# A change to a kernel

A Trainium2 kernel in Tile. Each change is traced through the code before it is run; then its result is given, and at the end why.

## The inputs

From the reference program:

~~~python
D_MODEL = 1024
BATCH = 1
SEQ = 1024
DEPTH = 1
D_MIX = D_MODEL
SB_HEAD_DIM = 64
SB_WIDTH = D_MIX // 2
SB_HEADS = SB_WIDTH // SB_HEAD_DIM
GDN_HEAD_DIM = 128
GDN_WIDTH = D_MIX - SB_WIDTH
GDN_HEADS = GDN_WIDTH // GDN_HEAD_DIM
CONV_WIDTH = 4
CHUNK = 64
BLOCK_Q = 128
EPS = 1e-6
IN_SPLITS = (SB_WIDTH, SB_WIDTH, SB_WIDTH, SB_WIDTH,
             GDN_WIDTH, GDN_WIDTH, GDN_WIDTH, GDN_WIDTH,
             GDN_HEADS, GDN_HEADS)
D_IN = sum(IN_SPLITS)
kernel_name = "hybrid_stickbreak_gated_deltanet_block"
_drawn_inputs = setup_inputs
def setup_inputs(seed: int = 0) -> dict:
    key = jax.random.key(seed)
    ks = jax.random.split(key, 10)
    f32 = jnp.float32
    x = jax.random.normal(ks[0], (BATCH, SEQ, D_MODEL), f32)
    norm1_w = 1.0 + 0.02 * jax.random.normal(ks[1], (DEPTH, D_MODEL), f32)
    w_in = jax.random.normal(ks[2], (DEPTH, D_MODEL, D_IN), f32) * D_MODEL ** -0.5
    sb_norm_w = 1.0 + 0.02 * jax.random.normal(ks[3], (DEPTH, SB_HEAD_DIM), f32)
    gdn_conv_w = jax.random.normal(ks[4], (DEPTH, CONV_WIDTH, 3 * GDN_WIDTH), f32) * CONV_WIDTH ** -0.5
    gdn_A_log = jnp.log(jax.random.uniform(ks[5], (DEPTH, GDN_HEADS), f32, 1.0, 16.0))
    dt = jnp.exp(jax.random.uniform(ks[6], (DEPTH, GDN_HEADS), f32, float(np.log(1e-3)), float(np.log(1e-1))))
    gdn_dt_bias = dt + jnp.log(-jnp.expm1(-dt))
    gdn_norm_w = 1.0 + 0.02 * jax.random.normal(ks[7], (DEPTH, GDN_HEAD_DIM), f32)
    w_out = jax.random.normal(ks[8], (DEPTH, D_MIX, D_MODEL), f32) * D_MIX ** -0.5
    final_norm_w = 1.0 + 0.02 * jax.random.normal(ks[9], (D_MODEL,), f32)
    return {"x": x, "norm1_w": norm1_w, "w_in": w_in, "sb_norm_w": sb_norm_w,
            "gdn_conv_w": gdn_conv_w, "gdn_A_log": gdn_A_log, "gdn_dt_bias": gdn_dt_bias,
            "gdn_norm_w": gdn_norm_w, "w_out": w_out, "final_norm_w": final_norm_w}
def setup_inputs(seed=0):
    import zlib
    import numpy as np
    out = dict(_drawn_inputs(seed))
    spreads = {}
    factors = {'norm1_w': 3.154, 'sb_norm_w': 6.45, 'gdn_norm_w': 7.69, 'final_norm_w': 2.846}
    for name, (base, spread) in spreads.items():
        noise = np.random.default_rng([zlib.crc32(name.encode()), seed]).standard_normal(out[name].shape)
        drawn = base * np.exp(spread * noise) if base else spread * noise
        out[name] = __import__('jax').numpy.asarray(drawn.astype(out[name].dtype))
    for name, factor in factors.items():
        out[name] = (out[name] * factor).astype(out[name].dtype)
    return out
~~~

## The kernel

This version passes the check below. Parts that the changes do not touch are left out, as marked.

~~~python
import heapq
from contextlib import ExitStack
import numpy as np
import concourse.bass as bass
import concourse.tile as tile
from concourse import mybir
from concourse.masks import make_identity
F32 = mybir.dt.float32
F32R = mybir.dt.float32r
I32 = mybir.dt.int32
AF = mybir.ActivationFunctionType
ALU = mybir.AluOpType
AX = mybir.AxisListType
P = 128
T = 1024
D = 1024
NB = T // P
NK = D // P
SBH = 8
SBD = 64
GH = 4
EPS = 1e-6
ORDER = "v0 k0 G0 v1 k1 G1 k2 G2 G3 k3 z0 z1 z2 z3 z4 z5 z6 z7".split()
WINDOWS = 6
OUT_WEIGHTS, DELTA, WEIGHTS, BANK, WINDOW, OUTPUT, RESULT, DECAYS = -1, 0, 2, 5, 10, 12, 20, 25
SAME = 130
HOPS = {"A": 145, "G": 75, "P": 197, "V": 130, "S": 900}
TO_PE = 70
PORT = 60
def _rsqrt(V, pool, y, a, n, tag):
    u = pool.tile([P, n], F32, tag=tag, name=tag) if pool else tag
    V.tensor_scalar(y.bitcast(I32), a.bitcast(I32), -0.5, float(0x5F3759DF), ALU.mult, ALU.add)
    for _ in range(3):
        V.scalar_tensor_tensor(u, y, -0.5, y, ALU.mult, ALU.mult)
        V.tensor_tensor(u, u, a, ALU.mult)
        r = V.scalar_tensor_tensor(y, u, 1.5, y, ALU.add, ALU.mult)
    return r
def _rsqrt1(V, y, a, h, u):
    V.tensor_scalar(y.bitcast(I32), a.bitcast(I32), -0.5, float(0x5F3759DF), ALU.mult, ALU.add)
    V.tensor_scalar(h, a, -0.5, None, ALU.mult)
    for _ in range(3):
        V.scalar_tensor_tensor(u, y, h, y, ALU.mult, ALU.mult)
        V.scalar_tensor_tensor(y, u, 1.5, y, ALU.add, ALU.mult)
class Op:
    def __init__(self, eng, ins, cost, prio, seq, table):
        self.eng, self.ins, self.cost, self.prio, self.seq, self.table = eng, ins, cost, prio, seq, table
        self.waits, self.ready, self.end, self.users, self.followers, self.begun = 0, 0.0, None, [], [], False
        self.port = False
class Region:
    def __init__(self, shape, space, before):
        self.free = int(np.prod(shape[1:]))
        self.space = space
        n = 1 if space == bass.MemoryType.PSUM else 4 * self.free if space == "SB" else -(-self.free * shape[0] // 16)
        self.writer = np.full(n, -1, np.int64)
        self.mark = np.zeros(n, bool)
        self.reads, self.ops, self.before, self.prev = [], [], before, None
# ... lines 57 to 72 left out
    def idle(self, now):
        return all(o.end is not None and o.end <= now for o in self.ops)
class Pool:
    def __init__(self, ck, pool, space="SB", before=()):
        self.ck, self.pool, self.space, self.before = ck, pool, space, list(before)
        self.slots, self.all, self.last = {}, [], {}
    def tile(self, shape, dtype, name, tag=None, bufs=1, turn=False):
        if tag is None:
            t = self.pool.tile(shape, dtype, name=name)
        else:
            t = self.pool.tile(shape, dtype, tag=tag, bufs=bufs, name=name)
        key = tag or name
        slots = self.slots.setdefault(key, [])
        before = list(self.before)
        if len(slots) == bufs:
            old = slots[0] if turn else next((r for r in slots if r.idle(self.ck.now)), slots[0])
            slots.remove(old)
            before += old.ops
        r = Region(shape, self.space, before)
        r.prev = self.last.get(key)
        self.last[key] = r
        slots.append(r)
        self.all.append(r)
        self.ck.regions[t.tensor.name] = r
        return t
    def room(self, tag, bufs):
        slots = self.slots.get(tag, ())
        return len(slots) < bufs or any(r.idle(self.ck.now) for r in slots)
    def ops(self):
        return [o for r in self.all for o in r.ops]
class Model:
    def __init__(self, engines):
        self.now, self.events, self.seq = 0.0, [], 0
        self.regions = {}
        self.heads = {e: [] for e in "VAGS"}
        self.busy = {e: False for e in "VAGS"}
        self.order = {e: [] for e in "VAGS"}
        self.pe, self.pe_busy, self.pe_began, self.table, self.dma = [], False, 0.0, None, 0.0
        self.prio, self.pe_rows = 0, 128
        self.held = {"V": 0.0, "G": 0.0}
        for e, real in engines.items():
            setattr(self, e, Recorder(self, e, real))
    def at(self, t, f, *args):
        self.seq += 1
        heapq.heappush(self.events, (t, self.seq, f, args))
    def advance(self):
        t, _, f, args = heapq.heappop(self.events)
        self.now = max(self.now, t)
        f(*args)
# ... lines 122 to 180 left out
    def hop(self, d, op):
        return SAME if d.eng == op.eng != "S" else HOPS[d.eng] + (TO_PE if op.eng == "P" else 0)
    def begin(self, op):
        op.begun = True
        for u in op.followers:
            self.wake(u, self.now)
    def wake(self, u, t):
        u.waits -= 1
        u.ready = max(u.ready, t)
        if not u.waits:
            if u.eng != "P":
                self.at(max(self.now, u.ready), self.arrive, u)
            elif u is self.pe[0]:
                self.pull()
    def finish(self, op):
        op.end = self.now
        for u in op.users:
            self.wake(u, op.end + self.hop(op, u))
        self.at(op.end + HOPS[op.eng] + TO_PE, lambda: None)
    def arrive(self, op):
        heapq.heappush(self.heads[op.eng], (op.prio, op.seq, op))
        if not self.busy[op.eng]:
            self.start(op.eng)
# ... lines 204 to 207 left out
        self.busy[eng] = True
# ... lines 209 to 224 left out
    def done(self, op):
        self.busy[op.eng] = False
        if op.eng != "S":
            self.finish(op)
        self.start(op.eng)
    def pull(self):
        if self.pe and not self.pe_busy and not self.pe[0].waits:
            op = self.pe[0]
            self.pe_busy = True
            self.begin(op)
            at = max(self.now, op.ready, self.pe_began + op.load)
            self.pe_began = at
            if op.rows != self.pe_rows:
                at += 150
                self.pe_rows = op.rows
            self.at(at + op.cost, self.pe_done)
    def pe_done(self):
        op = self.pe.pop(0)
        self.pe_busy = False
        self.finish(op)
        self.pull()
def rows(ap):
    return next(n for n in (32, 64, 128) if ap.shape[0] <= n)
class Recorder:
    def __init__(self, model, eng, real):
        self.model, self.eng, self.real = model, eng, real
    def __getattr__(self, name):
        f = getattr(self.real, name)
        def call(*args, **kw):
            ins = f(*args, **kw).ins
            aps = [x for x in (*args[1:], *kw.values()) if isinstance(x, bass.AP)]
            outs = [args[0]]
            if "accum_out" in kw:
                outs.append(kw["accum_out"])
                aps = [x for x in aps if x is not kw["accum_out"]]
            table = kw.get("func", args[2] if len(args) > 2 else None) if name == "activation" else None
            table = table if table in (AF.Exp, AF.Sigmoid) else None
            op = self.model.record(self.eng, ins, outs, aps, cost(self.eng, name, args, kw), table)
            op.port = shares(self.eng, name, outs, aps)
            return op
        return call
def shares(eng, name, outs, inputs):
    n = sum(ap.space != bass.MemoryType.PSUM and np.prod(ap.shape[1:]) > 1 for ap in inputs)
    if eng == "V" and name in ("tensor_scalar", "tensor_copy") and outs[0].space != bass.MemoryType.PSUM and outs[0].shape[-1] % 2 == 0:
        n += 1
    return eng == "G" and n > 0 or eng == "V" and n > 1
def contiguous(ap):
    n = 1
    for s, m in ap.ap[::-1][:-1] if ap.space != bass.MemoryType.DRAM else ap.ap[::-1]:
        if s != n and m > 1:
            break
        n *= m
    return 4 * n
# ... lines 278 to 306 left out
    def __init__(self, gen, prio, other):
        self.gen, self.prio, self.other = gen, prio, other
        self.waits, self.gate = [], None
    def ready(self, ck):
        if self.gate and not self.gate():
            return False
        return all(o.end is not None and o.end + HOPS[o.eng] + TO_PE <= ck.now for o in self.waits)
# ... lines 314 to 340 left out
def block(tc, xT_d, x_d, n1_d, wE_d, wQ_d, wC_d, conv_d, alog_d, dtb_d, mixw_d, wo_d, fnw_d, out_d):
    nc = tc.nc
    ck = Model({"V": nc.vector, "A": nc.scalar, "G": nc.gpsimd, "P": nc.tensor, "S": nc.sync})
    V, A, G, TE, S = ck.V, ck.A, ck.G, ck.P, ck.S
    with ExitStack() as top:
        top.enter_context(tc.manual_schedule(engines={mybir.EngineType.PE}))
        def open_pool(name, space="SB", ctx=top, before=(), **kw):
            if space != "SB":
                kw["space"] = getattr(bass.MemoryType, space)
            return Pool(ck, ctx.enter_context(tc.tile_pool(name=name, bufs=1, **kw)), space, before)
        cst = open_pool("cst")
        dr = open_pool("dr", bass.MemoryType.DRAM)
        ps = open_pool("ps", bass.MemoryType.PSUM)
        def pst(tag, bufs):
            return ps.tile([P, 512], F32, tag=tag, bufs=bufs, name=tag)
        pp = lambda: pst("pp", 2)
        pc = lambda: pst("pc", 1)
        pz = lambda: pst("pz", 4)
        po = lambda: pst("po", 1)
        step = cst.tile([P, 512], F32, name="step")
        ident = step[:, 384:512]
        sel = cst.tile([P, P], F32, name="sel")
# ... lines 363 to 365 left out
        rbc = cst.tile([P, T], F32, name="rbc")
# ... lines 367 to 369 left out
        sst, rst, ust = [cst.tile([P, 16], F32, name=n) for n in ("sst", "rst", "ust")]
        V.memset(step[:, 0:384], 0.0)
        rsg = cst.tile([P, GH, NB], F32, name="rsg")
        ssg = cst.tile([P, GH, NB], F32, name="ssg")
        rk = cst.tile([P, GH, NB], F32, name="rk")
        rq = cst.tile([P, GH, NB], F32, name="rq")
        ssq = cst.tile([P, GH, NB], F32, name="ssq")
        gsc = {n: cst.tile([P, GH, NB], F32, name=n) for n in ("beta", "cum", "eg", "neg", "egl", "kd")}
        qk_s = dr.tile([8, 2, P, T], F32R, name="qk_s")
        v_s = dr.tile([NB, P, SBH, 2, SBD], F32R, name="v_s")
        gate_s = dr.tile([NK, P, T], F32, name="gate_s")
        o_s = dr.tile([4, P, T], F32, name="o_s")
        ss_s = dr.tile([4, 4, 2, 256], F32, name="ss_s")
        rs_s = dr.tile([4, 4, 2, 256], F32, name="rs_s")
        og_s = dr.tile([NB, P, GH, P], F32, name="og_s")
        cum_s = dr.tile([2, GH, NB, P], F32, name="cum_s")
        dt_s = dr.tile([GH, 2, P, 4, P], F32, name="dt_s")
        xd0 = dr.tile([32, 32], F32, name="xd0")
# ... lines 388 to 391 left out
        xh = px.tile([P, NK, T], F32R, name="xh")
        xl = px.tile([P, NK, T], F32R, name="xl")
        s0_ctx = top.enter_context(ExitStack())
        s0 = open_pool("s0", ctx=s0_ctx)
        class Columns:
            def __init__(self, e):
                self.e, self.raw, self.hl = e, [], []
            def load(self):
                ck.prio, prio = WEIGHTS, ck.prio
                for u in range(2):
                    r = pr.tile([P, 512], F32, tag="wer", bufs=2, name="wer")
                    S.dma_start(r, wE_d[self.e, :, u * 512:u * 512 + 512])
                    self.raw.append(r)
                ck.prio = prio
            def split(self):
                ck.prio, prio = WEIGHTS, ck.prio
                r = self.raw[len(self.hl)]
                h = pr.tile([P, 4, P], F32R, tag="weh", bufs=3, name="weh")
                l = pr.tile([P, 4, P], F32R, tag="wel", bufs=3, name="wel")
                hf = h.rearrange("p k e -> p (k e)")
                A.activation(hf, r, AF.Copy)
                G.tensor_tensor(l.rearrange("p k e -> p (k e)"), r, hf.bitcast(F32), ALU.subtract)
                self.hl.append((h, l))
                ck.prio = prio
        def mm3(out, lh, ll, rh, rl, start, stop):
            TE.matmul(out, lh, rh, start=start, stop=False)
            TE.matmul(out, lh, rl, start=False, stop=False)
            TE.matmul(out, ll, rh, start=False, stop=stop)
        def q_evac(pt, i, half):
            t = s0.tile([P, 2, 512], F32, tag="xr", bufs=8, name="xq")
            hi, lo = t[:, 0, :], t[:, 1, :]
            A.activation(hi.bitcast(F32R), pt, AF.Copy)
            V.tensor_tensor(lo.bitcast(F32R), pt, hi, ALU.subtract)
            S.dma_start(qk_s[i, :, :, half * 512:(half + 1) * 512].rearrange("a p t -> p a t").bitcast(F32), t)
        chl = []
        for tag, bufs in (("kh", 1), ("kl", 1), ("q2", 1), ("v2a", 2), ("v2a", 2), ("cc", 2), ("cc", 2), ("sg7", 1)):
            chl.append(at_.tile([P, 2, 520], F32R, tag=tag, bufs=bufs, name="chl"))
        sm = at_.tile([P, 768], F32, tag="sg5", name="sm")
        ones, triu = [sm[:, i * P:(i + 1) * P] for i in range(2)]
        ga = sm[:, 384:448].rearrange("p (b e) -> p b e", e=8)
        xg, ab, ug, y1, y2, hn = [sm[:, 448 + 32 * i:480 + 32 * i].rearrange("p (h c) -> p h c", h=GH) for i in range(6)]
# ... lines 433 to 436 left out
        for k in range(NK):
            w = s0.tile([P, 512], F32, tag="wcr", bufs=6, name="wq")
            wh = s0.tile([P, 512], F32R, tag="wqh", bufs=2, name="wqh")
            wl = s0.tile([P, 512], F32R, tag="wql", bufs=2, name="wql")
            xr = s0.tile([P, T], F32, tag="xr", bufs=8, name="xr")
# ... lines 442 to 458 left out
        for b in range(NB):
            xr = s0.tile([P, T], F32, tag="xr", bufs=8, name="xr")
            S.dma_start(xr, x_d[b * P:(b + 1) * P, :])
            A.activation(xr, xr, AF.Square, accum_out=ssx[:, b:b + 1])
            wc = s0.tile([P, 520], F32, tag="wcr", bufs=6, name="wcr")
            S.dma_start(wc, wC_d[:, b, :])
            A.activation(chl[b][:, 0, :], wc, AF.Copy)
            V.tensor_tensor(chl[b][:, 1, :], wc, chl[b][:, 0, :].bitcast(F32), ALU.subtract)
        S.dma_start(conv, conv_d)
        S.dma_start(mixw, mixw_d)
# ... lines 469 to 474 left out
        def first(f, *args, **kw):
            ck.prio, prio = BANK, ck.prio
            f(*args, **kw)
            ck.prio = prio
        def v_evac(pt, b, col, h0):
            src = pt[:, col:col + 256].rearrange("p (h d) -> p h d", d=SBD)
            v2 = at_.tile([P, 4, 2, SBD], F32R, tag=("al", "ah")[b % 2], bufs=2, name="v2e")
            A.activation(v2[:, :, 0, :], src, AF.Copy, scale=rstd[:, b:b + 1])
            V.scalar_tensor_tensor(v2[:, :, 1, :], src, rstd[:, b:b + 1], v2[:, :, 0, :].bitcast(F32), ALU.mult, ALU.subtract)
            S.dma_start(v_s[b, :, h0:h0 + 4, :, :].bitcast(F32), v2.bitcast(F32))
        V.memset(ones, 1.0)
        G.affine_select(triu, ones, pattern=[[1, P]], compare_op=ALU.is_ge, fill=0.0, base=0, channel_multiplier=-1)
        def diagonal(dgp, g):
            dg = dgp[:, g % 2].rearrange("p (b t) -> p b t", b=2)
            V.tensor_tensor(dg, ident.unsqueeze(1).to_broadcast([P, 2, P]),
                            rstd[:, 2 * g:2 * g + 2].unsqueeze(2).to_broadcast([P, 2, P]), ALU.mult)
            return dg
        def row_scale(half, dgs):
            rp = pz()
            for g, dg in enumerate(dgs):
                TE.matmul(rp[:, 256 * g:256 * g + 256], ones, dg.rearrange("p b t -> p (b t)"), start=True, stop=True)
            V.tensor_copy(rbc[:, 512 * half:512 * half + 512], rp)
# ... lines 497 to 499 left out
        gd = open_pool("gd", ctx=gdn_ctx, before=s0.ops())
        xinv = [gd.tile([P, 4, P], F32, name=f"xinv{i}") for i in range(2)]
        w64 = gd.tile([64, 4, 64], F32, name="w64")
        edge = gd.tile([P, 3], F32, name="edge")
        for t in (*xinv, w64):
            G.memset(t, 0.0)
        flags = {}
        gst = {}
        busy = {**{f"w{b}": 0 for b in range(NB)}, "T": 0, "al": 0, "po": 0, "inv": 0}
        def values(part):
            cs = slice(264 * part, 264 + 256 * part)
            n = 264 - 8 * part
            for b in range(NB):
                if part == 0 and 4 < b < 7:
                    row_scale(b - 5, dgs)
                if part == 0 and 4 <= b < 6:
                    dgp = at_.tile([P, 2, 256], F32, tag="sg3", name="dg")
                    dgs = [diagonal(dgp, 2 * (b - 4) + g) for g in range(2)]
                yield lambda: ps.room("pp", 2)
                bs = slice(b * P, (b + 1) * P)
                pt = pp()
                for k in range(NK):
                    mm3(pt[:, 0:n], xh[:, k, bs], xl[:, k, bs], chl[k][:, 0, cs], chl[k][:, 1, cs], k == 0, k == NK - 1)
                    if k % 2 and k < NK - 1:
                        yield
                if part == 0:
                    V.tensor_scalar(ga[:, b, :], pt[:, 0:8], rstd[:, b:b + 1], None, ALU.mult)
                v_evac(pt, b, 8 - 8 * part, 4 * part)
                yield
            flags[f"v{part}"] = True
            if part == 1:
                yield lambda: "dec" in flags
                flags["sp"] = True
        def decays(me):
            n32 = GH * NB
            V.tensor_tensor(xg, ga[:, :, 4:8].rearrange("p c h -> p h c"), dtb.unsqueeze(2).to_broadcast([P, GH, NB]), ALU.add)
            V.scalar_tensor_tensor(ab, xg, -1.0, xg, ALU.mult, ALU.max)
            A.activation(ug, ab, AF.Exp, scale=-1.0)
            A.activation(ea, alog, AF.Exp)
            V.tensor_scalar(y1, ug, 2.0, None, ALU.add)
            V.reciprocal(y1, y1)
            V.tensor_tensor(y1, y1, ug, ALU.mult)
            V.tensor_tensor(y2, y1, y1, ALU.mult)
            V.tensor_scalar(hn, y2, 1.0 / 17.0, 1.0 / 15.0, ALU.mult, ALU.add)
            for c in (13.0, 11.0, 9.0, 7.0, 5.0, 3.0, 1.0):
                V.tensor_tensor(hn, hn, y2, ALU.mult)
# ... lines 546 to 568 left out
            cs = at_.tile([P, 2 * P], F32, tag="al", bufs=2, name="cs")
# ... lines 570 to 573 left out
            for h in range(GH):
                for g in range(2):
                    hc = slice(4 * g, 4 * g + 4)
                    dt = gd.tile([P, 4, P], F32, tag="dt", bufs=4, turn=True, name="dt")
# ... lines 578 to 586 left out
        def k_evac(i):
            def evac(pt, half):
                hs = slice(half * 512, (half + 1) * 512)
                lo = pr.tile([P, 512], F32R, tag="kt", bufs=2, name="kt")
                kt = lo.bitcast(F32)
                first(V.tensor_tensor, kt, pt, rbc[:, hs], ALU.mult)
                hi = pr.tile([P, 512], F32R, tag="sqh", bufs=1, name="sqh")
                A.activation(hi, kt, AF.Copy)
                G.tensor_tensor(lo, kt, hi.bitcast(F32), ALU.subtract)
                S.dma_start(qk_s[4 + i, 0, :, hs].bitcast(F32), hi.bitcast(F32))
                return S.dma_start(qk_s[4 + i, 1, :, hs].bitcast(F32), lo.bitcast(F32))
            return evac
        gate7 = []
        def z_evac(i):
            n = (i + 4) % NK
            def evac(pt, half):
                hs = slice(half * 512, (half + 1) * 512)
                zt = pr.tile([P, 512], F32, tag="kt", bufs=2, name="zt")
                first(V.tensor_tensor, zt, pt, rbc[:, hs], ALU.mult)
                zs = pr.tile([P, 512], F32, tag="sqh", bufs=1, name="zs")
                A.activation(zs, zt, AF.Sigmoid)
                r = G.tensor_tensor(zt, zt, zs, ALU.mult)
                if i == NK - 1:
                    gate7.append(zt)
                    return r
                return S.dma_start(gate_s[n, :, hs], zt)
            return evac
        def g_evac(h, kind):
            if kind == 1:
                gst[h] = dict(kq=[])
            if kind == 2:
                gst[h]["vt"] = gd.tile([P, NB, P], F32, tag="vt", name="vt")
            wv = conv[:, 4 * kind + h, :]
            def evac(pt, half):
                pre = gd.tile([P, 515], F32, tag="pre", bufs=2, name="pre")
# ... lines 622 to 632 left out
                if kind == 1:
                    gst[h]["kq"].append(gd.tile([P, 4, 2, P], F32, tag="kq", bufs=5, name="kq"))
# ... lines 635 to 642 left out
        def projections():
# ... lines 644 to 650 left out
            def take():
# ... lines 652 to 664 left out
                return None
            def split(nxt, n):
                while nxt and nxt[1] and len(nxt[1].hl) < n:
                    nxt[1].split()
# ... lines 669 to 712 left out
        def until(name):
            yield lambda: name in flags
            yield flags[name]
        def delta_pre():
            yield lambda: "v0" in flags
            yield from decays(pre)
            for h in range(GH):
                yield from until(f"G{h}1")
                yield lambda: h < 2 or f"c{2 * h - 3}" in flags
                yield from gdn_norms(h)
                for g in range(2):
                    u = 2 * h + g
                    yield lambda: u < 4 or f"i{u - 4}" in flags
                    yield from gdn_pre(h, g)
        def delta_late():
            for h in range(GH):
                yield from until(f"G{h}0")
                yield lambda: f"p{2 * h}" in flags
                yield from query_norms(h)
                for g in range(2):
                    u = 2 * h + g
                    yield from until(f"G{h}2" if g else f"G{h}2.0")
                    yield lambda: f"p{u}" in flags and (u < 2 or f"c{u - 2}" in flags)
                    yield from gdn_late(h, g)
            fl = lambda t: t.rearrange("p h c -> p (h c)")
            V.tensor_scalar(fl(ssq), fl(ssq), EPS, None, ALU.add)
            _rsqrt(V, gd, fl(rq), fl(ssq), GH * NB, "rru")
            flags["rq"] = True
        def delta_blocks():
            for h in range(GH):
                yield from gdn_blocks(h)
                flags[f"b{h}"] = True
        def delta_solve():
            for h in range(GH):
                for g in range(2):
                    yield lambda: f"b{h}" in flags
                    yield from gdn_inv(h, g)
                    flags[f"i{2 * h + g}"] = True
        def delta_scan():
            for h in range(GH):
                for g in range(2):
                    u = 2 * h + g
                    yield lambda: f"i{u}" in flags
                    yield from until(f"q{u}")
                    yield from gdn_chain(h, g)
                    flags[f"c{u}"] = True
            yield lambda: "rq" in flags
            t0 = gd.tile([P, GH, NB], F32, tag="yt", name="t0")
            V.tensor_tensor(t0, rq, rq, ALU.mult)
            V.scalar_tensor_tensor(ssg, ssg, 1.0 / (P * P), t0, ALU.mult, ALU.mult)
            V.tensor_scalar(ssg, ssg, EPS, None, ALU.add)
            fl = lambda t: t.rearrange("p h c -> p (h c)")
            _rsqrt(V, gd, fl(t0), fl(ssg), GH * NB, "tm")
            V.scalar_tensor_tensor(rsg, rq, P ** -0.5, t0, ALU.mult, ALU.mult)
            flags["g"] = True
        def gdn_norms(h):
            ss = gd.tile([P, NB], F32, tag="ss", name="ss")
            kns = []
            for g in range(2):
                kns.append(gd.tile([P, 4, P], F32, tag="kn", bufs=4, turn=True, name="kn"))
                tp = pz()
                for j in range(4):
                    TE.transpose(tp[:, j * P:(j + 1) * P], gst[h]["kq"][g][:, j, 0, :], ident)
                A.activation(kns[g].rearrange("p c d -> p (c d)"), tp, AF.Copy)
                for j in range(4):
                    js = tp[:, j * P:(j + 1) * P]
# ... lines 779 to 783 left out
            r2b = gd.tile([P, NB], F32, tag="r2b", bufs=2, turn=True, name="r2b")
            V.tensor_tensor(r2b, rr, rr, ALU.mult)
            V.tensor_tensor(r2b, r2b, gsc["beta"][:, h], ALU.mult)
            mr2b = gd.tile([P, NB], F32, tag="mr2b", name="mr2b")
            r = V.tensor_scalar(mr2b, r2b, -1.0, None, ALU.mult)
            nk = gd.tile([P, NB], F32, tag="nk", bufs=2, turn=True, name="nk")
            V.tensor_tensor(nk, ss, rr, ALU.mult)
            r2k = gd.tile([P, NB], F32, tag="r2k", bufs=2, turn=True, name="r2k")
            V.tensor_tensor(r2k, r2b, gsc["kd"][:, h], ALU.mult)
            for g in range(2):
                cs = slice(4 * g, 4 * g + 4)
                gst[h, g] = dict(kn=kns[g], r2b=r2b[:, cs], mr2b=mr2b[:, cs], nk=nk[:, cs], r2k=r2k[:, cs])
            yield r
        def query_norms(h):
            for g in range(2):
                tp = pz()
                for j in range(4):
                    TE.transpose(tp[:, j * P:(j + 1) * P], gst[h]["kq"][g][:, j, 1, :], ident)
                for j in range(4):
                    js = tp[:, j * P:(j + 1) * P]
                    A.activation(js, js, AF.Square, accum_out=ssq[:, h, 4 * g + j:4 * g + j + 1])
                yield
        def gdn_pre(h, g):
            kq, mr2b = gst[h]["kq"][g], gst[h, g]["mr2b"]
            nm = gd.tile([P, 4, P], F32, tag="dt", bufs=4, turn=True, name="dt")
            S.dma_start(nm, dt_s[h, g])
            gpt = pz()
            for j in range(4):
                TE.matmul(gpt[:, j * P:(j + 1) * P], kq[:, j, 0, :], kq[:, j, 0, :], start=True, stop=True)
            for j in range(4):
                r = V.scalar_tensor_tensor(nm[:, j, :], gpt[:, j * P:(j + 1) * P], mr2b[:, j:j + 1], nm[:, j, :], ALU.mult, ALU.mult)
            gst[h, g]["nm"] = nm
            flags[f"p{2 * h + g}"] = r
            yield
        def gdn_late(h, g):
            st = gst[h, g]
            kq, vt, nk = gst[h]["kq"][g], gst[h]["vt"], st["nk"]
            nkv = gd.tile([P, 4, P], F32, tag="nkv", bufs=2, turn=True, name="nkv")
            S.dma_start(nkv, cum_s[1, h, 4 * g:4 * g + 4].partition_broadcast(P))
            at = gd.tile([P, 4, P], F32, tag="at", bufs=2, turn=True, name="at")
# ... lines 824 to 840 left out
        def gdn_blocks(h):
            bd = dr.tile([32, 32, 32], F32, tag="bd", bufs=2, name="bd")
            xd = dr.tile([32, 1024], F32, tag="xd", bufs=2, name="xd")
            xs = gd.tile([P, 8, 32], F32, tag="xs", name="xs")
            S.dma_start(xs.rearrange("p r i -> p (r i)"),
                        xd0.rearrange("(g r) i -> g (r i)", g=4).unsqueeze(0).to_broadcast([32, 4, 256]))
            for g in range(2):
                yield from until(f"p{2 * h + g}")
                for b in range(4):
                    bs = slice(32 * b, 32 * b + 32)
                    S.dma_start(bd.rearrange("(c b) k i -> c b k i", b=4)[4 * g:4 * g + 4, b].rearrange("c k i -> k c i"), gst[h, g]["nm"][bs, :, bs])
            br = gd.tile([P, 32, 32], F32, tag="br", name="br")
            bf = br.rearrange("p k i -> p (k i)")
            S.dma_start(bf, bd.rearrange("n k i -> n (k i)").unsqueeze(1).to_broadcast([32, 4, 1024]))
            V.memset(bf[:, 0:1024:66], 0.0)
            V.memset(bf[:, 33:1024:66], 1.0)
            tm = gd.tile([P, 512], F32, tag="tm", name="tm")
            fold = tm[:, 0:450].rearrange("p (k m) -> p k m", m=15)
            G.tensor_tensor(fold, br[:, 0:30, 2:32:2], bf[:, 67:1024:66].unsqueeze(1).to_broadcast([P, 30, 15]), ALU.mult)
            G.tensor_tensor(br[:, 0:30, 3:32:2], br[:, 0:30, 3:32:2], fold, ALU.add)
            V.memset(bf[:, 0:1024:66], 1.0)
            for i in range(0, 32, 2):
                n = i + 2
                tm = gd.tile([P, 512], F32, tag="tm", name="tm")
                tv = tm[:, 0:16 * n].rearrange("p (r u k) -> p r u k", r=8, u=2)
                G.tensor_tensor(tv, xs[:, :, 0:n].unsqueeze(2).to_broadcast([P, 8, 2, n]),
                                br[:, 0:n, i:i + 2].rearrange("p k u -> p u k").unsqueeze(1).to_broadcast([P, 8, 2, n]), ALU.mult)
                V.tensor_reduce(xs[:, :, i:i + 2], tv, AX.X, ALU.add)
            S.dma_start(xd.rearrange("n (q f) -> (n q) f", q=4), xs.rearrange("p r i -> p (r i)"))
            yield lambda: h == 0 or f"i{2 * h - 1}" in flags
            xc = gd.tile([P, 8, 32], F32, tag="xc", name="xc")
            yield S.dma_start(xc, xd.rearrange("(c b) (r i) -> (b r) c i", b=4, i=32))
            wc = gd.tile([P, 8, 32], F32, tag="wc", name="wc")
            r = V.transpose(wc.rearrange("p c i -> p (c i)"), xc.rearrange("p c i -> p (c i)"))
            gst[h]["xc"], gst[h]["wc"] = xc, wc
            yield r
        def gdn_inv(h, g):
            nm = gst[h, g]["nm"]
            X, W = xinv[g], w64
            quads = [slice(32 * q, 32 * q + 32) for q in range(4)]
            yield lambda: busy["inv"] == 0 and (h == 0 or f"c{2 * h + g - 2}" in flags)
            busy["inv"] = 1
            xc, wc = [gst[h][n][:, 4 * g:4 * g + 4] for n in ("xc", "wc")]
            A.activation(W[0:32, :, 0:32], wc[0:32], AF.Copy)
            A.activation(W[32:64, :, 32:64], wc[32:64], AF.Copy)
            for q in range(4):
                A.activation(X[quads[q], :, quads[q]], xc[quads[q]], AF.Copy)
            y1p = pz()
            yv = y1p[:, 0:P].rearrange("p (c i) -> p c i", c=4)
            for q in range(2):
                o = 64 * q
                for c in range(4):
                    TE.matmul(yv[o + 32:o + 64, c, :], nm[o:o + 32, c, o + 32:o + 64], wc[o:o + 32, c, :], start=True, stop=True)
            y1 = gd.tile([P, 4, 32], F32, tag="yt", name="y1")
            for q in range(2):
                o = 64 * q
                r = V.tensor_copy(y1[o + 32:o + 64], yv[o + 32:o + 64])
            yield r
            x1p = pz()
            xv = x1p[:, 0:P].rearrange("p (c i) -> p c i", c=4)
            for q in range(2):
                o = 64 * q
                for c in range(4):
                    TE.matmul(xv[o:o + 32, c, :], y1[o + 32:o + 64, c, :], xc[o + 32:o + 64, c, :], start=True, stop=True)
            for c in range(4):
                TE.matmul(xv[32:64, c, :], xc[32:64, c, :], y1[32:64, c, :], start=True, stop=True)
            r = V.tensor_copy(W[32:64, :, 0:32], xv[32:64])
            for q in range(2):
                o = 64 * q
                A.activation(X[o:o + 32, :, o + 32:o + 64], xv[o:o + 32], AF.Copy)
            yield r
            y2p = pz()
            yv2 = y2p[:, 0:256].rearrange("p (c i) -> p c i", c=4)
            for c in range(4):
                TE.matmul(yv2[64:128, c, :], nm[0:64, c, 64:128], W[:, c, :], start=True, stop=True)
            y2 = gd.tile([P, 4, 64], F32, tag="yt", name="y2")
            yield A.activation(y2[64:128], yv2[64:128], AF.Copy)
            x2p = pz()
            xv2 = x2p[:, 0:256].rearrange("p (c i) -> p c i", c=4)
            for c in range(4):
                TE.matmul(xv2[0:64, c, :], y2[64:128, c, :], X[64:128, c, 64:128], start=True, stop=True)
            r = V.tensor_copy(X[0:64, :, 64:128], xv2[0:64])
            busy["inv"] = 0
            yield r
        def gdn_chain(h, g):
            st = gst[h, g]
            kq, kn, nkv, at = gst[h]["kq"][g], st["kn"], st["nkv"], st["at"]
            r2b, r2k = st["r2b"], st["r2k"]
            X = xinv[g]
            s_prev = gst[h].get("state")
            pend = []
            for j in range(4):
                c = 4 * g + j
                bank = pc()
                ks, tx = [bank[:, n * P:(n + 1) * P] for n in range(2)]
                if c == 0:
                    xc = nkv[:, 0, :]
                else:
                    TE.matmul(ks, kq[:, j, 0, :], s_prev, start=True, stop=True)
                    xc = gd.tile([P, P], F32, tag="xct", name="xct")
                    yield V.scalar_tensor_tensor(xc, ks, gsc["neg"][:, h, c:c + 1], nkv[:, j, :], ALU.mult, ALU.add)
                TE.matmul(tx, X[:, j, :], xc, start=True, stop=True)
                vr = gd.tile([P, P], F32, tag="vr", bufs=2, name="vr")
                r = None
                if c < NB - 1:
                    v2 = gd.tile([P, P], F32, tag="v2", bufs=2, name="v2")
                    r = V.tensor_scalar(v2, tx, r2k[:, j:j + 1], None, ALU.mult)
                t_vr = A.activation(vr, tx, AF.Copy, scale=r2b[:, j:j + 1])
                yield r
                if c < NB - 1:
                    ds = pz()[:, 0:P]
                    TE.matmul(ds, kn[:, j, :], v2, start=True, stop=True)
                    s_new = gd.tile([P, P], F32, tag="state", bufs=3, name="state")
                    if c == 0:
                        t_s = V.tensor_copy(s_new, ds)
                    else:
                        t_s = V.scalar_tensor_tensor(s_new, s_prev, gsc["egl"][:, h, c:c + 1], ds, ALU.mult, ALU.add)
                    yield None if pend else t_s
                if pend:
                    yield pend.pop()()
                def out(c=c, j=j, s_in=s_prev, vr=vr):
                    ob = pz()[:, 0:P]
                    if c > 0:
                        TE.matmul(ob, kq[:, j, 1, :], s_in, start=True, stop=False)
                    TE.matmul(ob, at[:, j, :], vr, start=(c == 0), stop=True)
                    oe = gd.tile([P, P], F32, tag="goe", name="goe")
                    A.activation(oe, ob, AF.Copy)
                    S.dma_start(og_s[c, :, h, :], oe)
                    A.activation(ob, ob, AF.Square, accum_out=ssg[:, h, c:c + 1])
                    return t_s
                pend.append(out)
                if c < NB - 1:
                    s_prev = s_new
            yield t_vr
            yield pend.pop()()
            gst[h]["state"] = s_prev
        hd = {}
        ccs = []
        def attention():
            yield lambda: "sp" in flags
            for i in range(2):
                ccs.append(at_.tile([P, T + 1], F32, tag="cc", bufs=2, name="cc"))
                V.memset(ccs[i][:, T:T + 1], 0.0)
            for h in range(SBH):
                yield lambda: f"k{h // 2}" in flags
                kh = at_.tile([P, T], F32R, tag="kh", name="kh")
                kl = at_.tile([P, T], F32R, tag="kl", name="kl")
                q2 = at_.tile([P, T], F32R, tag="q2", name="q2")
                v2 = at_.tile([P, NB, P], F32R, tag="v2a", bufs=2, name="v2a")
# ... lines 990 to 1007 left out
        def window(h, b):
            q2, kh, kl, v2 = hd[h]
            end = (b + 1) * P
            sg = at_.tile([P, end], F32, tag=f"sg{b}", name="sg")
# ... lines 1012 to 1028 left out
        def pair(h, p):
            v2 = hd[h][3]
            bs = (2 * p, 2 * p + 1)
            ts = slice(256 * p, 256 * p + 256)
            if h % 2:
                yield from until(f"e{h - 1}{p}")
            for b in bs:
                yield lambda: (h, b) in sgs
            sg = [sgs[h, b][0] for b in bs]
            yield [sgs[h, b][1] for b in bs]
            yield lambda: busy["T"] == 0
            busy["T"] = 1
            parts = []
            for j in range(p + 2):
                if j <= p:
                    yield lambda: busy["al"] < 2
                    busy["al"] += 1
                    tp = pz()
                    todo = [(u, k) for k in (2 * j, 2 * j + 1) for u in range(2) if bs[u] >= k]
                    n = len(todo) * P
                    for i, (u, k) in enumerate(todo):
                        TE.transpose(tp[:, i * P:(i + 1) * P], sg[u][:, k * P:(k + 1) * P], ident)
                    ah = at_.tile([P, 512], F32R, tag="ah", bufs=2, name="ah")
                    al = at_.tile([P, 512], F32R, tag="al", bufs=2, name="al")
                    A.activation(ah[:, 0:n], tp[:, 0:n], AF.Copy)
                    r = V.tensor_tensor(al[:, 0:n], tp[:, 0:n], ah[:, 0:n].bitcast(F32), ALU.subtract)
                    if j == p:
                        busy["T"] = 0
                        for b in bs:
                            busy[f"w{b}"] = 0
                    parts.append((ah, al, r))
                    yield
                if j == 0:
                    continue
                if j == 1:
                    yield lambda: busy["po"] == 0
                    busy["po"] = 1
                    ov = po()[:, 0:2 * P]
                    oe = at_.tile([P, 2 * P], F32, tag="oe", bufs=2, turn=True, name="oe")
                    if h % 2:
                        S.dma_start(oe[0:SBD], o_s[h // 2, 0:SBD, ts])
                ah, al, r = parts[j - 1]
                yield r
                for u in range(2):
                    k = 2 * (j - 1) + u
                    q0 = P if k == bs[1] else 0
                    for t in (ah, al):
                        TE.matmul(ov[:, q0:], v2[:, k, :], t[:, 256 * u:256 * u + 256 - q0], start=(k == 0 and t is ah), stop=(k == bs[1] and t is al))
                busy["al"] -= 1
                if j <= p:
                    yield
            r, x = (slice(0, SBD), slice(SBD, P))[::1 - 2 * (h % 2)]
            A.activation(oe[r], ov[x], AF.Copy)
            yield V.tensor_tensor(oe[r], ov[r], oe[r], ALU.add)
            busy["po"] = 0
            flags[f"e{h}{p}"] = S.dma_start(o_s[h // 2, r, ts], oe[r])
            if h % 2:
                yield A.activation(oe, oe, AF.Square)
                yield lambda: ps.room("pz", 4)
                sp = pz()[:, 0:256]
                TE.matmul(sp, sel, oe, start=True, stop=True)
                V.tensor_scalar(oe[0:2], sp[0:2], 1.0 / SBD, EPS, ALU.mult, ALU.add)
                flags[f"t{h // 2}{p}"] = S.dma_start(ss_s[h // 2, p], oe[0:2])
                yield
        def factors():
            for j, p in [(0, 3), (1, 3), (2, 3)] + [(3, p) for p in range(4)]:
                yield from until(f"t{j}{p}")
                m = 16 if j < 3 else 4
                ss, rs, us = [t[:, 0:m] for t in (sst, rst, ust)]
                src, dst = [(d[j] if j < 3 else d[j, p]).rearrange("p h t -> (p h t)" if j < 3 else "h t -> (h t)").rearrange("(q f) -> q f", f=m) for d in (ss_s, rs_s)]
                yield S.dma_start(ss, src)
                _rsqrt(V, None, rs, ss, m, us)
                r = S.dma_start(dst, rs)
                for b in range(NB) if j < 3 else (2 * p, 2 * p + 1):
                    flags[f"c{j}{b}."] = r
                yield
        wts = {}
        pools = {}
        def wo_raw(k):
            pool, tag, bufs = {4: (pools[0], "wor", 1), 5: (pools[0], "xr", 1), 6: (pools[0], "mh", 1), 7: (pools[0], "ml", 1),
                               0: (at_, "v2a", 2), 1: (at_, "kh", 1), 2: (at_, "sg7", 1), 3: (at_, "v2a", 2)}[k]
            r = pool.tile([P, D], F32, tag=tag, bufs=bufs, name="wor")
            wts[k] = r
            return S.dma_start(r, wo_d[k * P:(k + 1) * P, :])
        def wo_split(k):
            w, pool = wts[k], pools[k < 4]
            wh, wl = [pool.tile([P, D], F32R, name=f"wo{n}{k}") for n in "hl"]
            A.activation(wh, w, AF.Copy, scale=mixw[:, k:k + 1])
            wts[k] = (wh, wl, V.scalar_tensor_tensor(wl, w, mixw[:, k:k + 1], wh.bitcast(F32), ALU.mult, ALU.subtract))
        def out_weights():
# ... lines 1119 to 1139 left out
            fnw = wts["fnw"] = pools[1].tile([P, D], F32, name="fnw")
# ... lines 1141 to 1143 left out
        def mixed_delta():
            for b in range(NB):
                yield lambda: "wo" in flags and "z3" in flags and (b < 2 or "fnw" in flags and (b < 3 or f"m{b - 3}" in flags))
                fi = pools[0]
                mx = fi.tile([P, 512], F32, **(dict(tag="wor") if b % 3 == 2 else dict(tag="mx", bufs=2, turn=True)), name="mx")
                gt = pools[b % 3 // 2].tile([P, 4, P], F32, tag="gt", bufs=2 - b % 3 // 2, turn=True, name="gt")
# ... lines 1150 to 1156 left out
        def halves():
            return [(0, 1), (1, 1), (0, 0), (1, 0)] + [(b, g) for b in range(2, NB) for g in (1, 0)]
        def prepare():
            for b, g in halves():
                bs = slice(b * P, (b + 1) * P)
                if g:
# ... lines 1163 to 1166 left out
                    xr = pool.tile([P, D], F32, **(dict(tag="cc", bufs=2) if b % 2 else dict(tag="xr")), name="xr")
                    S.dma_start(xr, x_d[bs, :])
                    mh = pool.tile([P, NK, P], F32R, tag=("mh", "kl")[b % 2], name="mh")
                    ml = pool.tile([P, NK, P], F32R, tag=("ml", "q2")[b % 2], name="ml")
# ... lines 1171 to 1174 left out
                else:
                    yield lambda: all(f"c{j}{b}." in flags for j in range(4)) and "z6" in flags
                    oa, rb, ga = [pools[0].tile([P, n, P], F32, tag=t, bufs=2, turn=True, name=t) for t, n in (("oa", 4), ("rb", 4), ("ga", 3))]
# ... lines 1178 to 1186 left out
                fv = pools[0].tile([P, 512], F32, tag="mf", bufs=2, name="mf")
# ... lines 1188 to 1195 left out
        def product():
            ys = {}
            for b, half in halves():
# ... lines 1199 to 1208 left out
                if not half:
                    yield lambda: "fnw" in flags
                    y = pools[1].tile([P, D], F32, tag="y", bufs=2, name="y")
                    sy = pools[1].tile([P, 3], F32, tag="sy", bufs=2, name="sy")
# ... lines 1213 to 1233 left out
                ry = pools[1].tile([P, 1], F32, tag="ry", bufs=2, name="ry")
# ... lines 1235 to 1256 left out
        for ops in ck.order.values():
            for a, b in zip(ops, ops[1:]):
                tc.add_manual_dep(b.ins, a.ins.name, order, reason="order")
def kernel(x, norm1_w, w_in, sb_norm_w, gdn_conv_w, gdn_A_log, gdn_dt_bias, gdn_norm_w, w_out, final_norm_w):
    import numpy as np
    import concourse.bacc as bacc
    from concourse.bass_utils import run_bass_kernel_spmd
    arrays = layout(x, norm1_w, w_in, sb_norm_w, gdn_conv_w, gdn_A_log, gdn_dt_bias, gdn_norm_w, w_out, final_norm_w)
    nc = bacc.Bacc("TRN2", target_bir_lowering=False, num_devices=1, dynamic_dma_scratch_size=1024)
    args = [nc.dram_tensor(n, a.shape, mybir.dt.from_np(a.dtype), kind="ExternalInput").ap() for n, a in arrays.items()]
    args.append(nc.dram_tensor("out", (T, D), F32, kind="ExternalOutput").ap())
    with tile.TileContext(nc, schedule_with_timeline_sim=True) as tc:
        block(tc, *args)
    r = run_bass_kernel_spmd(nc, [arrays], core_ids=[0])
    return r.results[0]["out"].reshape(1, T, D)
# ... lines 1272 to 1287 left out
~~~

## The check

Each version is built for the chip and then run in the instruction-level simulator with its race detector on. The run must end, and the outputs must be finite and agree with the reference within bounds. A version can fail by a data race, a semaphore race, a deadlock, NaN or inf, wrong values, a read of memory that it has not written, or a refusal by the build. The simulator fills memory that was never written with NaN and refuses most reads of bytes that still belong to an earlier tile. Tile gives a tile its slot at its first write; tiles of one tag take their slots in the order in which the code first writes them, while other ready work may be reordered; a deadlock over slots is found when the kernel is built. The race detector takes semaphore waits and drains, with what follows from them, as order. Queue order serves between TensorE's matmuls and transposes, except in the row-tile case below; on another engine it does not order a compute instruction's write after an earlier compute instruction's read, whatever the distance. It also counts as data races, when nothing orders them, two engines on one PSUM bank and 32-partition quadrant, reads included; two matmuls from different row tiles of one tiling mode into one bank and quadrant; and two Pool instructions in which different Q7 cores both read or both write the same 16 partitions, the cores being counted from each operand's start partition. A wait on an engine's compute instruction covers its earlier compute instructions. Most reads of SBUF or PSUM bytes last written under another tensor's name are refused, padding included.

## Change 1, to the kernel above

~~~diff
--- before.py
+++ after.py
@@ -20,7 +20,7 @@
 SBD = 64
 GH = 4
 EPS = 1e-6
-ORDER = "v0 k0 G0 v1 k1 G1 k2 G2 G3 k3 z0 z1 z2 z3 z4 z5 z6 z7".split()
+ORDER = "v0 k0 G0 v1 G1 k1 G2 k2 G3 k3 z0 z1 z2 z3 z4 z5 z6 z7".split()
 WINDOWS = 6
 OUT_WEIGHTS, DELTA, WEIGHTS, BANK, WINDOW, OUTPUT, RESULT, DECAYS = -1, 0, 2, 5, 10, 12, 20, 25
 SAME = 130
@@ -499,13 +499,13 @@
         gdn_ctx = top.enter_context(ExitStack())
         gd = open_pool("gd", ctx=gdn_ctx, before=s0.ops())
         xinv = [gd.tile([P, 4, P], F32, name=f"xinv{i}") for i in range(2)]
-        w64 = gd.tile([64, 4, 64], F32, name="w64")
+        w64 = gd.tile([P, NB, 64], F32, name="w64")
         edge = gd.tile([P, 3], F32, name="edge")
         for t in (*xinv, w64):
             G.memset(t, 0.0)
         flags = {}
         gst = {}
-        busy = {**{f"w{b}": 0 for b in range(NB)}, "T": 0, "al": 0, "po": 0, "inv": 0}
+        busy = {**{f"w{b}": 0 for b in range(NB)}, "T": 0, "al": 0, "po": 0, "oe": 0}
         def values(part):
             cs = slice(264 * part, 264 + 256 * part)
             n = 264 - 8 * part
@@ -744,10 +744,9 @@
                 flags[f"b{h}"] = True
         def delta_solve():
             for h in range(GH):
-                for g in range(2):
-                    yield lambda: f"b{h}" in flags
-                    yield from gdn_inv(h, g)
-                    flags[f"i{2 * h + g}"] = True
+                yield lambda: f"b{h}" in flags
+                yield from gdn_inv(h)
+                flags[f"i{2 * h}"] = flags[f"i{2 * h + 1}"] = True
         def delta_scan():
             for h in range(GH):
                 for g in range(2):
@@ -757,7 +756,7 @@
                     yield from gdn_chain(h, g)
                     flags[f"c{u}"] = True
             yield lambda: "rq" in flags
-            t0 = gd.tile([P, GH, NB], F32, tag="yt", name="t0")
+            t0 = gd.tile([P, GH, NB], F32, tag="br", name="t0")
             V.tensor_tensor(t0, rq, rq, ALU.mult)
             V.scalar_tensor_tensor(ssg, ssg, 1.0 / (P * P), t0, ALU.mult, ALU.mult)
             V.tensor_scalar(ssg, ssg, EPS, None, ALU.add)
@@ -874,53 +873,55 @@
             r = V.transpose(wc.rearrange("p c i -> p (c i)"), xc.rearrange("p c i -> p (c i)"))
             gst[h]["xc"], gst[h]["wc"] = xc, wc
             yield r
-        def gdn_inv(h, g):
-            nm = gst[h, g]["nm"]
-            X, W = xinv[g], w64
+        def gdn_inv(h):
+            nms = [gst[h, g]["nm"] for g in range(2)]
+            nm = lambda r, c, cols: nms[c // 4][r, c % 4, cols]
+            W = w64
             quads = [slice(32 * q, 32 * q + 32) for q in range(4)]
-            yield lambda: busy["inv"] == 0 and (h == 0 or f"c{2 * h + g - 2}" in flags)
-            busy["inv"] = 1
-            xc, wc = [gst[h][n][:, 4 * g:4 * g + 4] for n in ("xc", "wc")]
+            both = [slice(0, 4), slice(4, 8)]
+            yield lambda: h == 0 or f"c{2 * h - 1}" in flags
+            xc, wc = gst[h]["xc"], gst[h]["wc"]
+            y1p = pz()
+            yv = y1p[:, 0:256].rearrange("p (c i) -> p c i", c=NB)
+            for q in range(2):
+                o = 64 * q
+                for c in range(NB):
+                    TE.matmul(yv[o + 32:o + 64, c, :], nm(slice(o, o + 32), c, slice(o + 32, o + 64)), wc[o:o + 32, c, :], start=True, stop=True)
+            y1 = W[:, :, 0:32]
             A.activation(W[0:32, :, 0:32], wc[0:32], AF.Copy)
             A.activation(W[32:64, :, 32:64], wc[32:64], AF.Copy)
-            for q in range(4):
-                A.activation(X[quads[q], :, quads[q]], xc[quads[q]], AF.Copy)
-            y1p = pz()
-            yv = y1p[:, 0:P].rearrange("p (c i) -> p c i", c=4)
-            for q in range(2):
-                o = 64 * q
-                for c in range(4):
-                    TE.matmul(yv[o + 32:o + 64, c, :], nm[o:o + 32, c, o + 32:o + 64], wc[o:o + 32, c, :], start=True, stop=True)
-            y1 = gd.tile([P, 4, 32], F32, tag="yt", name="y1")
             for q in range(2):
                 o = 64 * q
                 r = V.tensor_copy(y1[o + 32:o + 64], yv[o + 32:o + 64])
+            for q in range(4):
+                for g in range(2):
+                    A.activation(xinv[g][quads[q], :, quads[q]], xc[quads[q], both[g]], AF.Copy)
             yield r
             x1p = pz()
-            xv = x1p[:, 0:P].rearrange("p (c i) -> p c i", c=4)
+            xv = x1p[:, 0:256].rearrange("p (c i) -> p c i", c=NB)
+            for c in range(NB):
+                TE.matmul(xv[32:64, c, :], xc[32:64, c, :], y1[32:64, c, :], start=True, stop=True)
             for q in range(2):
                 o = 64 * q
-                for c in range(4):
+                for c in range(NB):
                     TE.matmul(xv[o:o + 32, c, :], y1[o + 32:o + 64, c, :], xc[o + 32:o + 64, c, :], start=True, stop=True)
-            for c in range(4):
-                TE.matmul(xv[32:64, c, :], xc[32:64, c, :], y1[32:64, c, :], start=True, stop=True)
             r = V.tensor_copy(W[32:64, :, 0:32], xv[32:64])
             for q in range(2):
                 o = 64 * q
-                A.activation(X[o:o + 32, :, o + 32:o + 64], xv[o:o + 32], AF.Copy)
+                for g in range(2):
+                    A.activation(xinv[g][o:o + 32, :, o + 32:o + 64], xv[o:o + 32, both[g]], AF.Copy)
             yield r
             y2p = pz()
-            yv2 = y2p[:, 0:256].rearrange("p (c i) -> p c i", c=4)
-            for c in range(4):
-                TE.matmul(yv2[64:128, c, :], nm[0:64, c, 64:128], W[:, c, :], start=True, stop=True)
-            y2 = gd.tile([P, 4, 64], F32, tag="yt", name="y2")
-            yield A.activation(y2[64:128], yv2[64:128], AF.Copy)
+            yv2 = y2p.rearrange("p (c i) -> p c i", c=NB)
+            for c in range(NB):
+                TE.matmul(yv2[64:128, c, :], nm(slice(0, 64), c, slice(64, 128)), W[0:64, c, :], start=True, stop=True)
+            yield A.activation(W[64:128], yv2[64:128], AF.Copy)
             x2p = pz()
-            xv2 = x2p[:, 0:256].rearrange("p (c i) -> p c i", c=4)
-            for c in range(4):
-                TE.matmul(xv2[0:64, c, :], y2[64:128, c, :], X[64:128, c, 64:128], start=True, stop=True)
-            r = V.tensor_copy(X[0:64, :, 64:128], xv2[0:64])
-            busy["inv"] = 0
+            xv2 = x2p.rearrange("p (c i) -> p c i", c=NB)
+            for c in range(NB):
+                TE.matmul(xv2[0:64, c, :], W[64:128, c, :], xinv[c // 4][64:128, c % 4, 64:128], start=True, stop=True)
+            for g in range(2):
+                r = V.tensor_copy(xinv[g][0:64, :, 64:128], xv2[0:64, both[g]])
             yield r
         def gdn_chain(h, g):
             st = gst[h, g]
@@ -1061,8 +1062,9 @@
                 if j == 0:
                     continue
                 if j == 1:
-                    yield lambda: busy["po"] == 0
+                    yield lambda: busy["po"] == 0 and busy["oe"] < 2
                     busy["po"] = 1
+                    busy["oe"] += 1
                     ov = po()[:, 0:2 * P]
                     oe = at_.tile([P, 2 * P], F32, tag="oe", bufs=2, turn=True, name="oe")
                     if h % 2:
@@ -1090,6 +1092,7 @@
                 V.tensor_scalar(oe[0:2], sp[0:2], 1.0 / SBD, EPS, ALU.mult, ALU.add)
                 flags[f"t{h // 2}{p}"] = S.dma_start(ss_s[h // 2, p], oe[0:2])
                 yield
+            busy["oe"] -= 1
         def factors():
             for j, p in [(0, 3), (1, 3), (2, 3)] + [(3, p) for p in range(4)]:
                 yield from until(f"t{j}{p}")
~~~

### Trace

1. Inventory, in diff order.
- `ORDER`: G1 moves ahead of k1, and G2 ahead of k2.
- `w64`: `[64, 4, 64]` to `[P, NB, 64]`, in pool gd.
- `busy`: "inv" dropped, "oe" added.
- `delta_solve`: one `gdn_inv(h)` per head, which sets both i flags.
- `t0`: tag "yt" to "br".
- `gdn_inv`: both groups at once (c = 0..7). y1 and y2 live inside W. There are four pz banks per head, and the x1p matmuls are reordered.
- `pair`: the gate `busy["oe"] < 2` with its increment, and a decrement at the end.

2. `ORDER`. Could a consumer wait for a projection that now waits for it? The delta side waits on `G{h}1`, `G{h}0`, `G{h}2`, p, c, i, b and q flags, plus "v0" and "rq". Attention waits on "sp" and `k{h // 2}`. No printed delta gate names a k flag, so moving G1 earlier only supplies delta sooner. G2 may wait on chain flags because "kq" has 5 slots: heads 0 and 1 take four, and the second kq of head 2 needs a head-0 slot. That gate would be in `projections`, which is left out. Those chains need only heads 0 and 1, both projected before G2 in either order. No printed cycle results.

3. Space. Old w64 takes 4·64·4 = 1024 B per partition; new takes 8·64·4 = 2048 B. The printed "yt" users were y1 (512 B), y2 (1024 B) and t0 (128 B), and all three are gone, which frees 1024 B. The net is zero over printed users. Whether an omitted line still uses "yt" cannot be seen. t0 needs 128 B in a "br" slot of 4096 B.

4. t0 in "br". Could its first write precede the last `br` in the code? `delta_scan` reaches t0 after c7, which needs i7, then b3. `gdn_blocks(3)` has by then recorded every access to its br. t0 is written in full by `V.tensor_tensor(t0, rq, rq, ALU.mult)` before it is read. `_rsqrt` writes `fl(t0)` after `V.scalar_tensor_tensor(ssg, ...)` read it. No other tile of tag "br" follows among the printed lines.

5. `gdn_inv`, first stage, h = 0. `yv = y1p[:, 0:256]` gives [P, 8, 32]. For q = 0, the lhsT is `nm(slice(0,32), c, slice(32,64))` on rows 0..31, with output on partitions 32..63. For q = 1, rows 64..95 go to partitions 96..127. At c = 5, nm gives `nms[1][r, 1, cols]`, which is correct for group 1. Do two row tiles share a quadrant? Quadrant 1 gets only row tile 0, and quadrant 3 only row tile 64. The widest write is 1024 B, inside one bank.

6. y1 as `W[:, :, 0:32]`. V writes W[32:64, :, 0:32] and W[96:128, :, 0:32]. A writes W[0:32, :, 0:32] and W[32:64, :, 32:64]. Do these overlap? On partitions 32..63 the columns are 0..31 against 32..63; elsewhere the partitions differ. The y1p matmuls read wc rather than W, so moving them ahead of the A copies loses no input.

7. x1p. First `xv[32:64] = xc[32:64].T @ y1[32:64]`: row tile 32, quadrant 1. Then o = 0 uses rows 32..63 into quadrant 0, and o = 64 uses rows 96..127 into quadrant 2. Each quadrant is fed by one row tile. Every matmul is a one-shot `start=True, stop=True`; the Trainium skill's PSUM page says `first_mm` clears bits and not data, so the earlier columns survive.

8. Next, `V.tensor_copy(W[32:64, :, 0:32], xv[32:64])` overwrites y1[32:64]. Is y1 still needed there? Its readers are the x1p matmuls for quadrants 1 and 0, both written earlier in the code. V's read of xv depends on the quadrant-1 matmuls; the quadrant-0 ones also read these W bytes as lhsT, now later on the PE queue. The tile tracker records that read-then-write pair as a dependency, as semaphores are Tile's work, so the copy waits for them. Dependence on the value is safe too, since xv sits in PSUM. V reads quadrant 1 while A reads quadrants 0 and 2, and same-bank pairs are serialised anyway.

9. y2p. `y2p.rearrange("p (c i) -> p c i", c=NB)` gives 8·64 = 512 columns, exactly one bank. The rhs `W[0:64, c, :]` has top left wc, top right the memset zero, bottom left xv and bottom right wc. Does anything ever write W[0:32, :, 32:64]? Stage writes touch rows 0..31 only in columns 0..31, and the y2 copy touches rows 64..127. The zero therefore lasts through h = 3. Output partitions are 64..127, from rows 0..63 alone.

10. y2 into `W[64:128]`. It overwrites y1[96:128], whose readers are the x1p matmuls for o = 64, coded earlier. The shape [64, 8, 64] matches. The final product has lhsT `W[64:128, c, :]` and rhs `xinv[c // 4][64:128, c % 4, 64:128]`, both starting at partition 64. That rhs holds quads 2 and 3, X[64:96, 96:128] from xv[64:96], and zero at X[96:128, 64:96]. It is complete before use. At c = 7 it is xinv[1], slot 3. The result goes to xinv[g][0:64, :, 64:128] for both g: [64, 4, 64] each.

11. Reuse across heads. inv(1) waits for c1, so both chains of head 0 have recorded their reads of xinv. inv(3) waits for c5. `gdn_blocks(1)` writes the single-slot xc and wc after i1, set once inv(0) has recorded all its reads. nm for u = 4 takes the slot of u = 0 after i0, and that flag now comes no earlier than the full inv(0). Removing "inv" leaves one sequential caller, so nothing interleaves inside W.

12. Generator cycle after batching? inv(1) needs b1 (from p2, p3 and i1) and c1. c1 needs q1, from late(0,1), whose gates are p1 and G02. pre(1) waits only on G11, since `h < 2`. For h = 2, norms wait on c1; u = 4 waits on i0 and u = 5 on i1, both set. b2 then needs p4, p5, i3; inv(2) needs c3; c3 needs q3, which needs c1. For h = 3, norms wait on c3, and p6 needs i2, p7 i3. Each chain ends at an earlier event.

13. "oe" gate. Every pair, p = 0 included (`range(2)`), reaches j == 1 once and adds 1. The decrement stands outside `if h % 2`, so even heads return it as well. Can two holders block each other? Past j == 1 a holder needs al < 2, T no longer, po only if current, or pz room. Suppose A waits at j = 1 for oe with al = 1, and B has al = 2. The holders that have dropped po need no al and end once pz is idle in model time. With one current po holder short of al, A and B would both have to keep theirs. The parts are gated by T order: a pair leaves T only at j == p, and po is taken at j == 1, so for p ≥ 1 the T holder also takes po.

14. That leaves this question: T holder B, past j = 1, holds po and wants al while al = 2. The al units are one of B's own, pending at `parts[j - 1]`, plus one of A's, if A waits with p finished. For B to hold po while A waits at j = 1, B needs a part at j = 0 and one at j = 1: al = 1 (A) + 1 = 2, so B stops at its j = 1 al wait before po. Then A takes po once free and lowers al. The new condition only delays A until a holder ends, and holders need no al after their last product. It closes.

15. Weighing. No fault follows from a printed line. The riskiest new access is the overwrite of y1 inside W by `V.tensor_copy(W[32:64, :, 0:32], xv[32:64])`, closed by the tracked reads of the x1p matmuls coded before it. Remaining doubts are the hidden gates in `projections`, slot order for "oe", and any hidden "yt" user. The forecast is a pass.

Verdict before the run: it passes the check (chance of passing: 80 in 100).

### Result

The version passed the check. It also gave the right result on a Trainium2 chip.

## Why change 1 passed

A near version deadlocked:

~~~text
DeadlockException: Deadlock detected!
Tile oe_4250 (needed by I-4251, InstDMACopy from kernel.py::254) is waiting for a slot of tag 'oe' (without tag= or offset=, a tile's tag is its name) of pool 'att' (bufs=2); all of that tag's slots are held by oe_4062, oe_4169.
Tile pz_4410 (needed by I-4411, InstMatmult from kernel.py::254) is waiting for a slot of tag 'pz' (without tag= or offset=, a tile's tag is its name) of pool 'ps' (bufs=4); all of that tag's slots are held by pz_4284, pz_4363, pz_4371, pz_4387.
If the tiles on a line above must be live at the same time, raise bufs= for their tag or give some of them another tag.
[cut]
~~~

From that version to this one:

~~~diff
--- before.py
+++ after.py
@@ -506,5 +506,5 @@
         flags = {}
         gst = {}
-        busy = {**{f"w{b}": 0 for b in range(NB)}, "T": 0, "al": 0, "po": 0, "inv": 0}
+        busy = {**{f"w{b}": 0 for b in range(NB)}, "T": 0, "al": 0, "po": 0, "oe": 0}
         def values(part):
             cs = slice(264 * part, 264 + 256 * part)
@@ -1063,6 +1063,7 @@
                     continue
                 if j == 1:
-                    yield lambda: busy["po"] == 0
+                    yield lambda: busy["po"] == 0 and busy["oe"] < 2
                     busy["po"] = 1
+                    busy["oe"] += 1
                     ov = po()[:, 0:2 * P]
                     oe = at_.tile([P, 2 * P], F32, tag="oe", bufs=2, turn=True, name="oe")
@@ -1092,4 +1093,5 @@
                 flags[f"t{h // 2}{p}"] = S.dma_start(ss_s[h // 2, p], oe[0:2])
                 yield
+            busy["oe"] -= 1
         def factors():
             for j, p in [(0, 3), (1, 3), (2, 3)] + [(3, p) for p in range(4)]:
~~~

The place most likely to break is the end of an odd-head `pair`. It clears `busy["po"]`, then yields at the Square of `oe` and at `ps.room("pz", 4)`, and only afterwards codes `TE.matmul(sp, sel, oe, ...)` and the store of `oe[0:2]`. Without a count, two such pairs can be suspended while a third finds po free and codes its load into a new `oe`.

The near version's message fits this: `oe_4250`, needed by an InstDMACopy, waits while `oe_4062` and `oe_4169` hold both slots, and `pz_4410`, needed by an InstMatmult, waits while four tiles hold "pz". The full cycle is cut, so it is likely, not shown, that the matmul of `sp` is the waiting one.

The two versions differ only in the counter and in the entry "inv", which no line of either reads. `busy["oe"] < 2` admits a third tile only after one holder reaches `busy["oe"] -= 1`, past every access to its own `oe`; the decrement stands outside `if h % 2`, so even heads return theirs too. The deciding rule, from the check's statement and the message, is that tiles of one tag are first written in code order and wait when all slots are held.

The merged inverse holds as well: the copy over `W[32:64, :, 0:32]` is coded after all x1p matmuls that read `y1`, and Tile orders it. The kernel before the change lacks the counter and passed; nothing printed guards it there but the order in which its generators ran.

The trace in hindsight. The forecast was right. Steps 6 to 10 closed the merged inverse; steps 13 and 14 closed the new gate against blocking but missed what it prevents: a third `oe` coded before an older one's last reads.

Step 13 is false in "for p ≥ 1 the T holder also takes po": at p = 1, `busy["T"] = 0` runs at j = 1, before the po wait, so it holds only from p = 2.

Step 5 is false in "The widest write is 1024 B": each matmul writes 32 columns, 128 B; 1024 B is the area of all eight.

Steps 13 and 14 also miscount `busy["al"]`: A with 1 and B with 2 cannot stand together under `busy["al"] < 2`, and a pair that waits at j = 1 holds one unit only at p = 0 and two at p = 1. With two held, B stops at its j = 0 wait, so the conclusion stands.

The other counts agree with the code. The pass settles the doubts about `projections`, a hidden "yt" user and the "oe" slot order. Steps 2, 3 and 12 leaned on left-out lines.

To carry over. When interleaved generators share a tag with few slots, check that a new tile can be taken only after the code of some earlier holder has passed its last access, including accesses that follow a yield after the PSUM bank is released.
